# A change to a kernel

A Trainium2 kernel in raw Bass. Each change is traced through the code before it is run; then its result is given, and at the end why.

## The inputs

From the reference program:

~~~python
D_MODEL = 1024
BATCH = 1
SEQ = 512
DEPTH = 1
HEAD_DIM = 64
NSA_HEADS = 8
NSA_KV_HEADS = 2
SWA_HEADS = 8
SWA_KV_HEADS = 2
N_HEADS = NSA_HEADS + SWA_HEADS
MIX_WIDTH = N_HEADS * HEAD_DIM
CMP_LEN = 32
CMP_STRIDE = 16
CMP_HIDDEN = 128
SEL_LEN = 64
N_SEL = 16
NSA_WINDOW = 512
NSA_Q_BLOCK = 64
SWA_WINDOW = 128
SWA_Q_BLOCK = 128
D_FF = 2816
CONV_W = 3
PLE_DIM = 256
RMS_EPS = 1e-6
NEG_INF = -1e30
FORCE_BONUS = 1e6
NSA_Q_W = NSA_HEADS * HEAD_DIM
NSA_KV_W = NSA_KV_HEADS * HEAD_DIM
NSA_GATE_W = 3 * NSA_HEADS
SWA_Q_W = SWA_HEADS * HEAD_DIM
SWA_KV_W = SWA_KV_HEADS * HEAD_DIM
IN_SPLITS = [NSA_Q_W] + [NSA_KV_W] * 6 + [NSA_GATE_W, SWA_Q_W, SWA_KV_W, SWA_KV_W]
IN_WIDTH = sum(IN_SPLITS)
IN_SPLIT_POINTS = [int(v) for v in np.cumsum(IN_SPLITS)[:-1]]
DEPTH_2 = 2
CTX_LEN = 256
GRID_W = 64
N_MIXERS = 2
N_LAYERS_A = (DEPTH_2 + 1) // 2
N_LAYERS_B = DEPTH_2 // 2
BRANCH_WIDTH = D_MODEL
DA_HEAD_DIM = 64
DA_HEADS = BRANCH_WIDTH // (2 * DA_HEAD_DIM)
def setup_inputs(seed=0):
    out = dict(first_inputs(seed))
    for name, value in second_inputs(seed + 1).items():
        if name != "x":
            out[name + "_2"] = value
    return out
def setup_inputs(seed=0):
    import zlib
    import numpy as np
    out = dict(_drawn_inputs(seed))
    spreads = {}
    factors = {'cmp_pe_k': 8.0,
     'cmp_pe_v': 5.615,
     'attn_post_g': 3.562,
     'mlp_pre_g': 3.393,
     'conv_b': 8.0,
     'mlp_post_g': 5.152,
     'ada_b_2': 4.837,
     'pre_g_2': 3.731,
     'post_g_2': 4.706,
     'a_lambda_2': 3.996,
     'a_subln_g_2': 6.148,
     'b_qk_g_2': 8.0}
    for name, (base, spread) in spreads.items():
        noise = np.random.default_rng([zlib.crc32(name.encode()), seed]).standard_normal(out[name].shape)
        drawn = base * np.exp(spread * noise) if base else spread * noise
        out[name] = __import__('jax').numpy.asarray(drawn.astype(out[name].dtype))
    for name, factor in factors.items():
        out[name] = (out[name] * factor).astype(out[name].dtype)
    return out
~~~

## The kernel

This version passes the check below. Parts that the changes do not touch are left out, as marked.

~~~python
import math
from contextlib import ExitStack, contextmanager
import numpy as np
import concourse.bass as bass
from concourse import mybir
F32 = mybir.dt.float32
F32R = mybir.dt.float32r
I32 = mybir.dt.int32
ALU = mybir.AluOpType
ACT = mybir.ActivationFunctionType
AX = mybir.AxisListType
P = 128
S = 512
C = 256
D = 1024
KD = D // P
TX, TC = S // P, C // P
TA = TX + TC
HD = 64
GD = 128
GROUPS, PER_G = 2, 4
NCMP, CMP_W = 31, 32
CMP_L, CMP_ST = 32, 16
PE_IN = 256
FF = 2816
KF = FF // P
# ... lines 27 to 33 left out
NSA_BIAS_W = S + TX * CMP_W
SWA_BIAS_W = 2 * P
# ... lines 36 to 44 left out
class Counter:
    def __init__(self, prog, name, start=0):
        self.h = prog.ctx.enter_context(prog.nc.semaphore(name))
# ... lines 48 to 53 left out
class Engine:
    def __init__(self, prog, e, name, compute=True):
        self.e, self.seen = e, {}
        self.settled = prog.ctx.enter_context(prog.nc.semaphore(name + "_settled"))
        self.done = Counter(prog, name + "_done", HEAD) if compute else None
        if compute:
            e.sem_inc(self.done.h, HEAD)
        prog.engines.append(self)
    def wait(self, *marks):
        for m in marks:
            if m is None:
                continue
            if isinstance(m, (list, tuple)):
                self.wait(*m)
                continue
            fixed = m.loop is None or m.coeff == 0 or not m.loop.active
            key = (m.sem.name, fixed)
            const = m.value() if fixed else m.const
            if self.seen.get(key, -1) >= const:
                continue
            self.seen[key] = const
            self.e.wait_ge(m.sem.h, m.value())
    def mark(self, instr):
        return self.done.inc(instr)
    def settle(self):
        self.e.sem_inc(self.settled, 1)
    def last(self):
        return Mark(self.done, self.done.const, self.done.coeff, self.done.loop)
# ... lines 82 to 85 left out
    def set(self, *marks):
        self.marks, self.fresh = [m for m in marks if m is not None], True
    def get(self):
        loop = self.prog.loop_now
        if loop is None or self.fresh:
            return list(self.marks)
        before = []
        for cname, off in self.prog.counts.get((loop.name, self.name), []):
            c = self.prog.by_name(cname)
            before.append(Mark(c, loop.base[cname] + off - c.coeff, c.coeff, loop))
        return list(self.marks) + before
# ... lines 97 to 99 left out
class Prog:
    def __init__(self, nc, ctx, counts):
        self.nc, self.ctx, self.counts = nc, ctx, counts
# ... lines 103 to 110 left out
    def meet(self):
        engines = (self.pe, self.act, self.dve)
        for a in engines:
            a.wait(*[b.last() for b in engines])
    @contextmanager
    def loop(self, name, n):
# ... lines 117 to 133 left out
        for x in self.lasts:
            if x.fresh:
                self.counts[(name, x.name)] = [(m.sem.name, m.const - start[m.sem.name]) for m in x.marks if m.loop is loop]
# ... lines 137 to 140 left out
class Weights:
    def __init__(self, prog):
        self.p = prog
        c, nc = prog.ctx, prog.nc
        self.raw = c.enter_context(nc.sbuf_tensor("w_raw", [P, 2, 2, 512], F32))
        self.hi = c.enter_context(nc.sbuf_tensor("w_hi", [P, 2, KD, 512], F32R))
        self.lo = c.enter_context(nc.sbuf_tensor("w_lo", [P, 2, KD, 512], F32R))
# ... lines 148 to 150 left out
        self.ready = [[Last(prog, f"w_ready{s}_{q}") for q in range(KD // 2)] for s in range(2)]
        self.turn = 0
    def push(self, sources, row0=0, chunks=KD, gain=None):
        p, slot = self.p, self.turn
        self.turn = 1 - self.turn
        width = max(c0 + n for c0, n, _ in sources)
        for q in range(0, chunks, 2):
# ... lines 158 to 166 left out
            if gain is not None:
                p.pool.wait(gain[1])
# ... lines 169 to 183 left out
    def release(self, mark):
        self.w.tile_read[self.slot].set(mark)
# ... lines 186 to 189 left out
def split(prog, hi, lo, ps, ready, free=None, scale=None, twin=None):
    act, dve = prog.act, prog.dve
    act.wait(ready, free)
    a = act.mark(act.e.activation(hi, ps, ACT.Copy, scale=1.0 if scale is None else scale))
    if twin is not None:
        a = act.mark(act.e.copy(twin, ps))
    dve.wait(a)
    if scale is not None:
        b = dve.mark(dve.e.scalar_tensor_tensor(lo, ps, scale, hi, ALU.mult, ALU.subtract))
    else:
        b = dve.mark(dve.e.tensor_tensor(lo, ps, hi, ALU.subtract))
    return a, b
class Kernel:
    def __init__(self, nc, ins, outs, counts):
        self.nc, self.ins, self.outs = nc, ins, outs
        self.ctx = ExitStack()
# ... lines 206 to 208 left out
    def sb(self, ctx, name, shape, dt=F32, side="left"):
        return ctx.enter_context(self.nc.sbuf_tensor(name, shape, dt, side=side))
    def load(self, out, src, sem=None):
# ... lines 212 to 223 left out
    def rsqrt(self, out, ssq, count, ready):
        dve, n = self.p.dve, out.shape[-1]
        t = self.newton[:, 0:n]
        def step(instr):
            m = dve.mark(instr)
            dve.wait(m)
            return m
        dve.wait(ready, dve.last())
        step(dve.e.tensor_scalar(ssq, ssq, 1.0 / count, EPS, ALU.mult, ALU.add))
        step(dve.e.tensor_scalar(t.bitcast(I32), ssq.bitcast(I32), 1, None, ALU.logical_shift_right))
        step(dve.e.tensor_scalar(out.bitcast(I32), t.bitcast(I32), -1, 0x5F3759DF, ALU.mult, ALU.add))
        for _ in range(3):
            step(dve.e.scalar_tensor_tensor(t, out, -0.5, out, ALU.mult, ALU.mult))
            step(dve.e.tensor_tensor(t, t, ssq, ALU.mult))
            m = step(dve.e.scalar_tensor_tensor(out, t, 1.5, out, ALU.add, ALU.mult))
        return m
    def turn_tile(self, row, t, cols, banks, ready, gain=None, shift=None, tmp=None):
        p = self.p
        pe, act, dve = p.pe, p.act, p.dve
        hi, lo = (x[:, :, t * P:(t + 1) * P] for x in cols)
        per = KD // 2
        for g, b in enumerate(banks):
# ... lines 246 to 251 left out
            src = self.ps[:, b, :].rearrange("p (k n) -> p k n", k=per)
# ... lines 253 to 256 left out
            act.wait(m, self.tmp_read[g] if shift is not None else None)
# ... lines 258 to 273 left out
    def squares(self, halves, junk, i, ready):
        act = self.p.act
        act.wait(ready)
        for hf in range(2):
            m = act.mark(act.e.activation(junk[:, hf * 512:(hf + 1) * 512], halves[hf], ACT.Square,
                                          accum_out=self.halves[:, hf, i:i + 1]))
        return m
    def inverse_rms(self, i0, i1, ready):
        dve = self.p.dve
        dve.wait(ready)
        m = dve.mark(dve.e.tensor_tensor(self.stat[:, 0, i0:i1], self.halves[:, 0, i0:i1], self.halves[:, 1, i0:i1], ALU.add))
        return self.rsqrt(self.stat[:, 1, i0:i1], self.stat[:, 0, i0:i1], D, m)
    def scale_rows(self, out, x, i, ready):
        act = self.p.act
        act.wait(ready)
        return act.mark(act.e.activation(out, x, ACT.Copy, scale=self.stat[:, 1, i:i + 1]))
    def normed_adder(self, x, gain, y, loaded, rows, store):
        p = self.p
        act, dve = p.act, p.dve
        xs, normed, y_read = {}, {}, {}
        def squares_of_x(t):
            return self.squares((x[:, t, 0:512], x[:, t, 512:D]), rows[:, t, :], 2 * t + 3, xs[t])
        def add(t, banks, done):
# ... lines 297 to 302 left out
            if before:
                normed[t - 1] = self.scale_rows(rows[:, t - 1, :], x[:, t - 1, :], 2 * t + 1, r)
            dve.wait(r, loaded[t])
            for hf in range(2):
                c = slice(hf * 512, (hf + 1) * 512)
                a = dve.mark(dve.e.scalar_tensor_tensor(yt[:, c], v[hf], self.stat[:, 1, 2 * t:2 * t + 1], gain(t)[:, c],
# ... lines 309 to 313 left out
        def last():
            t = max(xs)
            m = squares_of_x(t)
# ... lines 317 to 323 stand in the diff
                ready[t + 1] = turn_in(t + 1)
            banks = [2 * (t % 2) + nh if beside is None else nh for nh in range(2)]
            done = []
            for nh in range(2):
                done.append(self.rows_product(cols, weights[nh], KD, t, banks[nh], 0, 512, ready[t]))
                weights[nh].release(done[nh])
                if beside is not None:
                    beside(t, nh, banks[nh], done[nh])
                if t >= 2 and nh == 0:
                    turn_out(t - 2)
# ... lines 334 to 341 stand in the diff
        for k in range(chunks):
            p.pe.wait(tile.ready(k))
            m = three(p.pe.e, self.ps[:, bank, out_c0:out_c0 + n],
                      (cols[0][:, k0 + k, t * P:(t + 1) * P], cols[1][:, k0 + k, t * P:(t + 1) * P]),
                      tile.hl(k, c0, n), start and k == 0, stop and k == chunks - 1)
        return p.pe.mark(m)
    def cols_product(self, cols, tile, chunks, bank, c0, ready, n=S):
# ... lines 349 to 355 left out
    def attention(self, units, st, pbuf, ptbuf, wide, filler=None):
# ... lines 357 to 360 left out
        scored, weights, turned, valued, posted = {}, {}, {}, {}, {}
        def banks(b0, n, w):
            return ([b0, b0 + 1], w // 2) if w > 512 else ([b0 if wide else b0 + n % 2], w)
        def view(bs, rows, cols):
            return self.ps[0:rows, bs[0]:bs[0] + 2, 0:cols] if len(bs) == 2 else self.ps[0:rows, bs[0], 0:cols]
        def folded(x, bs):
            return x.rearrange("p (a b) -> p a b", a=2) if len(bs) == 2 else x
# ... lines 368 to 373 stand in the diff
                    m = pe.e.matmul(self.ps[:, b, 0:cols], q, k(u["k0"] + c * cols, u["k0"] + (c + 1) * cols),
                                    start=i == 0, stop=i == len(u["qk"]) - 1)
            scored[n] = pe.mark(m)
        def softmax(n):
            u = units[n]
            bs, cols = banks(S0, n, u["w"])
            sc, s, pr = view(bs, P, cols), st[:, n % 4, :], pbuf[:, n % n_p, 0:u["w"]]
            dve.wait(scored[n])
            if u["bias"] is not None:
                dve.wait(u.get("bias_ready"))
                dve.settle()
                a = dve.mark(dve.e.tensor_tensor_reduce(sc, sc, u["bias"], 1.0, u.get("init", 3e38), ALU.add, ALU.min,
# ... lines 386 to 398 left out
        def turn(n):
            u = units[n]
            nk, kw = -(-u["w"] // P), min(P, u["w"])
            bs, cols = banks(T0, n, nk * P)
            pe.wait(weights[n], [self.bank[b].get() for b in bs])
            for j in range(nk):
                c = j * P
                m = pe.e.transpose(self.ps[0:kw, bs[c // cols], c % cols:c % cols + P],
                                   pbuf[:, n % n_p, c:c + kw], self.ident[:, :])
            m = pe.mark(m)
            act.wait(m, valued.get(n - n_pt))
            turned[n] = act.mark(act.e.copy(folded(ptbuf[0:kw, n % n_pt, 0:nk * P], bs), view(bs, kw, cols)))
            for b in bs:
                self.bank[b].set(turned[n])
        def values(n):
            u = units[n]
            nk, kw, vw = -(-u["w"] // P), min(P, u["w"]), u["vw"]
# ... lines 416 to 422 left out
            dve.wait(valued[n], weights[n])
# ... lines 424 to 447 left out
    def build(self):
        nc, p, ins, ctx = self.nc, self.p, self.ins, self.ctx
        self.n_loads, self.stores = 0, []
        self.ps = ctx.enter_context(nc.psum_tensor("ps", [P, 8, 512], F32))
        self.bank = [Last(p, f"bank{b}") for b in range(8)]
        self.w = Weights(p)
        self.ident = self.sb(ctx, "ident", [P, P])
# ... lines 455 to 460 left out
        self.stat = self.sb(ctx, "stat", [P, 2, 20])
        self.squares_y = self.sb(ctx, "squares_y", [P, TX, 2])
# ... lines 463 to 477 left out
        self.x_dram = nc.dram_tensor("x_scratch", [P, TX, D], F32).ap()
# ... lines 479 to 493 left out
        with ExitStack() as s_mod:
            with ExitStack() as s:
                h = self.sb(s, "h_hi", [P, KD, S], F32R, "right"), self.sb(s, "h_lo", [P, KD, S], F32R, "right")
                h_ready = self.block_one_attention(h, s)
# ... lines 498 to 501 left out
            lx, gain = self.block_one_down(x, y, s)
            h6_stack = ExitStack()
            h = (self.sb(h6_stack, "h6_hi", [P, KD, TA * P], F32R), self.sb(h6_stack, "h6_lo", [P, KD, TA * P], F32R))
            h_ready = self.block_one_gate(x, y, lx, gain, h)
# ... lines 506 to 515 left out
        p, ins = self.p, self.ins
# ... lines 517 to 526 left out
    def attention_groups(self, s, h, orow):
        p, nc, ins = self.p, self.nc, self.ins
        pe, act, dve, pool = self.engines4
        w_in = ins["w_in"]
        sb = lambda n, sh, dt=F32: self.sb(s, n, sh, dt)
        w1 = [sb(f"cmp_w1_{n}", [P, 16, P]) for n in "kv"]
        w2 = [sb(f"cmp_w2_{n}", [P, HD]) for n in "kv"]
# ... lines 534 to 547 left out
        junk = pbuf[:, 1:3, :].rearrange("p a n -> p (a n)")
# ... lines 549 to 562 left out
        pe.wait(wg_ready, h_ready, self.bank[0].get())
# ... lines 564 to 579 left out
        klo = sb("k_lo", [P, 2, S], F32R)
# ... lines 581 to 586 left out
        bias = sb("alibi", [P, PER_G, NSA_BIAS_W + SWA_BIAS_W])
# ... lines 588 to 597 left out
        with p.loop("groups", GROUPS) as g:
# ... lines 599 to 682 left out
            for e in range(PER_G):
                for t in range(TX):
# ... lines 685 to 688 left out
                    for j in range(2):
                        c = HD * (1 + j)
                        units.append(dict(
                            qk=qk(e, t, lambda a, b, j=j: khh[:, j, a:b], lambda a, b, j=j: klo[0:HD, j, a:b]), k0=0,
                            w=(t + 1) * P, bias=bias[:, e, (TX - 1 - t) * P:S], vw=HD,
                            v=lambda k, c=c: v[:, k, c:c + HD], post=nsa_post(e, t, 1 + j)))
            for e in range(PER_G):
                for t in range(TX):
                    k0 = max(0, t - 1)
                    w = (t + 1 - k0) * P
                    units.append(dict(
                        qk=qk(4 + e, t, lambda a, b: khh[:, 2, a:b], lambda a, b: klo[HD:P, 0, a:b]), k0=k0 * P, w=w,
                        bias=bias[:, e, NSA_BIAS_W + SWA_BIAS_W - w:NSA_BIAS_W + SWA_BIAS_W], vw=HD,
# ... lines 702 to 705 left out
    def gelu_small(self, hid, x, ready):
# ... lines 707 to 715 left out
        dve.wait(b, self.p.pe.last())
# ... lines 717 to 721 left out
    def modulation_block(self, layer, j):
        act, dve = self.p.act, self.p.dve
        src = self.ins["ada_w_2"][layer].rearrange("(k p) n -> p k n", p=P)
# ... lines 725 to 734 left out
        for k in range(KD):
            load(k + self.n_pieces - 1)
            i = k % self.n_pieces
            dve.wait(loaded[k], self.csil_ready, self.acc_read.get() if k == 0 else dve.last())
# ... lines 739 to 747 left out
    def modulation_sum(self, layer, j, bank):
        pe, dve = self.p.pe, self.p.dve
        pe.wait(self.acc_ready.get(), self.bank[bank].get(), self.const_ready)
        for stream in range(2):
            for c in range(4):
                m = pe.e.matmul(self.ps[:, bank, 4 * stream + c:4 * stream + c + 1], self.acc[:, stream, c * P:(c + 1) * P],
                                self.ones[:, 0:1], start=True, stop=True)
        m = pe.mark(m)
        self.acc_read.set(m)
        dve.wait(m)
        b = dve.mark(dve.e.tensor_tensor(self.mod[:, 2 * layer:2 * layer + 2, bass.ds(j * 4, 4)],
                                         self.ps[:, bank, 0:8].rearrange("p (s c) -> p s c", s=2),
                                         self.adab[:, layer:layer + 1, bass.ds(j * 4, 4)].to_broadcast([P, 2, 4]), ALU.add))
        self.bank[bank].set(b)
    def modulation_end(self, layer, bank):
        pe, dve = self.p.pe, self.p.dve
        stored = []
        for stream in range(2):
            m, n = self.mod[:, 2 * layer + stream, :], 2 * layer + stream
            dve.wait(dve.last())
            dve.mark(dve.e.scalar_tensor_tensor(m[:, KD:2 * KD], m[:, KD:2 * KD], 1.0, self.gx[:, 2 + layer, :], ALU.add, ALU.mult))
            a = dve.mark(dve.e.tensor_tensor(m[:, 2 * KD:3 * KD], m[:, 2 * KD:3 * KD], self.postg[:, layer, :], ALU.mult))
            if n == 3:
                continue
            pe.wait(a, self.bank[bank].get())
            t = pe.mark(pe.e.transpose(self.ps[0:KD, bank, 0:P], m[:, 2 * KD:3 * KD], self.ident[:, :]))
            dve.wait(t, self.acc_read.get())
            turned = self.acc[0:KD, stream, 0:P]
            a = dve.mark(dve.e.tensor_copy(turned, self.ps[0:KD, bank, 0:P]))
            self.bank[bank].set(a)
            stored.append(self.store(self.gate_dram[n, :].rearrange("(k p) -> k p", k=KD), turned, a))
        self.acc_read.set(*stored)
    def project_out(self, s, h, rows):
        p, ins = self.p, self.ins
        act, dve = p.act, p.dve
        x = self.sb(s, "x2", [P, TX, D])
        gain = self.sb(s, "post1", [P, D])
        y = self.sb(s, "y2", [P, 2, D])
        lx = [self.load(gain[:, :], self.row(ins["attn_post_g"]))]
# ... lines 787 to 795 left out
        add, last, normed = self.normed_adder(x, lambda t: gain, y, [[lx[0], m] for m in lx[1:]], rows, store)
        def turn_in(t):
            return self.turn_tile(rows[:, t, :], t, h, (4, 5), start)
        def turn_out(t):
            out[t] = self.turn_tile(rows[:, t, :], t, h, (6, 7), normed[t], gain=self.gx[:, 1, :])
        self.tiles_product(TX, h, w, turn_in, add, last, turn_out)
        for _ in mod:
# ... lines 803 to 808 left out
        self.gated = self.sb(s, "g_hi", [P, KF, S], F32R), self.sb(s, "g_lo", [P, KF, S], F32R)
# ... lines 810 to 812 left out
    def block_one_down(self, x, y, s_x):
        p, ins = self.p, self.ins
        act = p.act
        self.modulation_end(0, 4)
        gain = self.sb(s_x, "post4", [P, D], F32, "right")
        lx = [self.load(gain[:, :], self.row(ins["mlp_post_g"]))]
        lx += [self.load(x[:, t, :], self.x_dram[:, t, :]) for t in range(TX)]
        square = self.squares_y
        with self.s_gated as s:
            parts = (8, 6, 4, 4)
            with p.loop("w_down", 2) as nh:
# ... lines 824 to 837 stand in the diff
                    half = y[:, t, bass.ds(nh * 512, 512)]
                    act.settle()
                    act.mark(act.e.activation(half, self.ps[:, t, :], ACT.Square, accum_out=square[:, t, bass.ds(nh, 1)]))
                    act.wait(act.last())
# ... lines 842 to 848 stand in the diff
        p, ins = self.p, self.ins
        pe, act, dve, pool = self.engines4
        conv = self.sb(s, "conv_wb", [P, 4, KF])
        lc = [self.load(conv[:, 0:3, :], ins["conv_w"]), self.load(conv[:, 3, :], ins["conv_b"])]
# ... lines 853 to 855 left out
        act.wait(lc)
        dve.wait(lc)
        pe.wait(h_ready)
        def tile(col, col_u, j, b0, mod=None, steps=(0, 0), summed=None):
            w = self.w.push([(0, FT, ins["w_gate_up"][:, col]), (FT, FT, ins["w_gate_up"][:, col_u])])
# ... lines 861 to 866 left out
            for e in range(2):
# ... lines 868 to 874 left out
                for r in (1, 0):
                    d = 2 - r
                    dve.wait(a, dve.last())
# ... lines 878 to 905 left out
    def block_one_gate(self, x, y, lx, gain, h):
        p, ins = self.p, self.ins
        pe, act, dve = p.pe, p.act, p.dve
        KP = PE_IN // P
        with ExitStack() as s:
            prow, pcol = self.sb(s, "p_rows", [P, TX, PE_IN]), self.sb(s, "p_cols", [P, KP, S])
            wp = self.sb(s, "w_ple", [P, KP, D])
            th = self.sb(s, "gate_tanh", [P, 2, 512])
            ctx = self.sb(s, "ctx5", [P, TC, D])
            junk, tmp = self.sb(s, "junk5", [P, D]), self.sb(s, "tmp5", [P, 2, 512])
            lp = [self.load(prow[:, :, :], ins["p"].rearrange("(t p) d -> p t d", p=P)),
# ... lines 917 to 937 stand in the diff
                m = dve.mark(dve.e.tensor_tensor(x[:, t, :], x[:, t, :], y[:, t, :], ALU.add))
                return self.turn_tile(x[:, t, :], t, h, (4, 5), m)
            def beside(t, nh, bank, done):
                pe.wait(pcol_ready, self.bank[2 + nh].get())
                for k in range(KP):
                    m = pe.e.matmul(self.ps[:, 2 + nh, :], pcol[:, k, t * P:(t + 1) * P], wp[:, k, nh * 512:(nh + 1) * 512],
                                    start=k == 0, stop=k == KP - 1)
                m = pe.mark(m)
                act.wait(done, th_read[nh].get())
                a = act.mark(act.e.activation(th[:, nh, :], self.ps[:, bank, :], ACT.Tanh, scale=0.5))
# ... lines 948 to 953 left out
                dve.wait(done)
                xs[t] = dve.mark(dve.e.scalar_tensor_tensor(half, th[:, nh, :], 0.5, half, ALU.mult, ALU.add))
                th_read[nh].set(xs[t])
                if t >= 2 and nh == 1:
                    turn_out(TX + t - 2)
            def norm_x(t):
                m = self.squares((x[:, t, 0:512], x[:, t, 512:D]), y[:, t, :], t, xs[t])
                r = self.inverse_rms(t, t + 1, m)
                normed[t] = self.scale_rows(y[:, t, :], x[:, t, :], t, r)
            def add(t, banks, done):
                self.store(self.x_dram[:, t, :], x[:, t, :], xs[t])
                if t > 0:
                    norm_x(t - 1)
            def turn_out(t):
# ... lines 968 to 980 stand in the diff
    def ctx_in(self):
        return self.ins["ctx_2"].rearrange("(t p) d -> p t d", p=P)
    def second_block(self, h, h_ready):
        p, ins = self.p, self.ins
        act, dve = p.act, p.dve
        with ExitStack() as s:
            rows = self.sb(s, "rows6", [P, TA, D])
            with ExitStack() as s2:
                self.differential_heads(s2, h, h_ready, rows)
                p.meet()
            with ExitStack() as s2:
                x, gain = self.sb(s2, "x7", [P, TA, D]), self.sb(s2, "post7", [P, 2, D])
# ... lines 993 to 995 left out
                lx = [self.load(x[:, t, :], self.x_dram[:, t, :]) for t in range(TX)]
                lx += [self.load(x[:, TX:TA, :], self.ctx_in())] * TC
                w = [self.w.push([(0, 512, ins["w_out_2"][0][:, nh * 512:(nh + 1) * 512])],
                                 gain=(self.gsub[:, 1:2], self.gsub_ready)) for nh in range(2)]
                start = dve.last()
# ... lines 1001 to 1004 left out
                add, last, normed = self.normed_adder(x, lambda t: gain[:, t // TX, :], y, [[lg, m] for m in lx], rows, store)
                def turn_in(t):
                    return self.turn_tile(rows[:, t, :], t, h, (4, 5), start)
# ... lines 1008 to 1017 stand in the diff
        n = x.shape[1]
        shape = [P, n, half]
        dve.wait(ready, dve.last())
# ... lines 1021 to 1024 left out
        m = dve.mark(dve.e.tensor_tensor(t2[:, :, half:2 * half], x[:, :, 0:half], a[:, :, half:2 * half].to_broadcast(shape), ALU.mult))
        dve.wait(m)
        return dve.mark(dve.e.tensor_tensor(out, out, t2, ALU.add)), m
    def differential_heads(self, s, h, h_ready, orow):
# ... lines 1029 to 1035 stand in the diff
        qst, khh = sb("q6", [P, 2, 2, T6], F32R), sb("k6_hi", [P, 2, 2, T6], F32R)
        klo = sb("k6_lo", [P, 2, T6], F32R)
        v = sb("v6", [P, 2, TA, P])
        zg = sb("z6", [P, 2, TA, P])
# ... lines 1040 to 1043 left out
        pbuf, ptbuf = sb("p6", [P, 1, T6]), sb("pt6", [P, 2, T6])
        rot_read = Last(p, "rot_read6")
        prepared = [Last(p, f"head_prepared{b}") for b in range(2)]
        attended = [Last(p, f"head_attended{b}") for b in range(2)]
# ... lines 1048 to 1053 left out
                                                    lamb[:, (2 * j + 1) * HD:(2 * j + 2) * HD], 1.0, 0.0,
                                                    ALU.mult, ALU.add, lam[:, j:j + 1]))
        act.wait(m)
        a = act.mark(act.e.activation(lam[:, 2:4], lam[:, 0:2], ACT.Exp))
# ... lines 1058 to 1066 stand in the diff
                for j in range(2):
                    m = pe.e.transpose(self.ps[:, TB, j * 256 + e * P:j * 256 + (e + 1) * P],
                                       rot[:, 2 * j:2 * j + 2, :].rearrange("p a n -> p (a n)"), self.ident[:, :])
                m = pe.mark(m)
                rot_read.set(m)
                if e == 1:
                    c0, c1 = (t - 1) * P, (t + 1) * P
                    for sub in range(2):
                        hi, lo = (slice(0, HD), slice(HD, P)) if sub == 0 else (slice(HD, P), slice(0, HD))
                        q = self.ps[sub * HD:(sub + 1) * HD, TB, 0:256]
                        k = self.ps[sub * HD:(sub + 1) * HD, TB, 256:512]
                        _, l = split(p, qst[hi, b, sub, c0:c1], qst[lo, b, sub, c0:c1], q, m, None, scale=-(HD ** -0.5))
                        split(p, khh[hi, b, sub, c0:c1], klo[hi, b, c0:c1], k, m, l, twin=khh[lo, b, sub, c0:c1])
                    self.bank[TB].set(act.last(), dve.last())
            roped = {}
            act.wait(attended[b].get())
# ... lines 1083 to 1090 stand in the diff
                    if k == KD - 1:
                        m = pe.mark(m)
                    if k == 3 and t > 0:
                        turn(t - 1)
                    yield
# ... lines 1096 to 1100 left out
                if t >= TX:
                    act.wait(rot_read.get())
                    a = act.mark(act.e.copy(r, x))
                va = act.mark(act.e.copy(v[:, b, t, :], self.ps[:, bank, 256:384]))
                if t < TX:
                    a, _ = self.rope(r, rot2[:, :, :], x, cos[:, t, :], sin[:, t, :], HD // 2, [va, rot_read.get()])
                dve.wait(va)
                d = dve.mark(dve.e.scalar_tensor_tensor(zg[:, b, t, :], zg[:, b, t, :], 1.0, z, ALU.add, ALU.mult))
                self.bank[bank].set(va, d)
                roped[t] = a
            tile.release(m)
            yield
            turn(TA - 1)
            prepared[b].set(act.last(), dve.last())
        def attend(hd, b, filler):
            def post(t, sub):
                def f(o, s_):
                    a = dve.mark(dve.e.reciprocal(s_[:, 3:4], s_[:, 1:2]))
# ... lines 1119 to 1123 left out
                    dst = orow[:, t, bass.ds(hd * P, P)]
                    a = dve.mark(dve.e.scalar_tensor_tensor(dst, o, s_[:, 4:5], o1[:, :], ALU.mult, ALU.add))
                    act.wait(a, act.last())
# ... lines 1127 to 1129 left out
            units = []
            for t in (0, 4, 1, 5, 2, 3):
                for sub in range(2):
                    q0, hi = t * P, slice(sub * HD, (sub + 1) * HD)
                    units.append(dict(
                        qk=[(qst[:, b, sub, q0:q0 + P], lambda a0, a1, sub=sub: khh[:, b, sub, a0:a1]),
                            (qst[hi, b, sub, q0:q0 + P], lambda a0, a1, hi=hi: klo[hi, b, a0:a1])],
                        k0=0 if t < TX else S, w=T6 if t < TX else C, bias=None, vw=P,
                        v=lambda k: v[:, b, k, :], post=post(t, sub)))
# ... lines 1139 to 1145 stand in the diff
                pass
            r = self.rsqrt(ss[:, 1, 0:TA], ss[:, 0, 0:TA], P, act.last())
            dve.wait(r)
            for t in range(TA):
# ... lines 1150 to 1165 stand in the diff
        T6 = TA * P
        with ExitStack() as s2:
            sb = lambda n, sh, dt=F32: self.sb(s2, n, sh, dt)
            cos, sin = sb("cos_b", [P, TX, GD // 2]), sb("sin_b", [P, TX, GD])
            gq, gk = sb("gq", [P, GD]), sb("gk", [P, GD])
            khi, klo = sb("k8_hi", [P, 2, T6], F32R), sb("k8_lo", [P, 2, T6], F32R)
            v = sb("v8", [P, TA, 256])
            qhi, qlo = sb("q8_hi", [P, 2, 2, S], F32R), sb("q8_lo", [P, 2, 2, S], F32R)
# ... lines 1174 to 1177 left out
            junk = sb("junk8", [P, GD])
            pbuf, ptbuf = sb("p8", [P, 1, T6]), sb("pt8", [P, 2, T6])
            small = [self.load(cos[:, :, :], ins["cos_b"]), self.load(sin[:, :, :], ins["sin_b"]),
                     self.load(gq[:, :], self.row(ins["b_qk_g_2"][0:GD])),
                     self.load(gk[:, :], self.row(ins["b_qk_g_2"][GD:2 * GD]))]
            dve.wait(small)
# ... lines 1184 to 1191 stand in the diff
                    dve.wait(r, g_ready)
                    u = t - 1 + e
                    for a in range(2):
                        dst = raw if u < TX else rot
                        m = dve.mark(dve.e.scalar_tensor_tensor(dst[:, e, a, :], raw[:, e, a, :], ss[:, 1, 2 * e + a:2 * e + a + 1],
                                                                gain[:, :], ALU.mult, ALU.mult))
                    if u < TX:
                        m, _ = self.rope(rot[:, e, :, :], rot2[:, :, :], raw[:, e, :, :], cos[:, u, :], sin[:, u, :], GD // 2, m)
                    raw_read.set(m)
                    return m
                def turn(t, roped):
                    pe.wait(roped, self.bank[TB].get())
                    for e in range(2):
                        for a in range(2):
                            m = pe.e.transpose(self.ps[:, TB, (2 * e + a) * P:(2 * e + a + 1) * P], rot[:, e, a, :], self.ident[:, :])
                    m = pe.mark(m)
# ... lines 1208 to 1214 stand in the diff
                    if k in (1, 2):
                        return rope(t, k - 1, r)
                    if k == 5:
                        turn(t, r)
                    return r
# ... lines 1220 to 1227 stand in the diff
                        if k == KD - 1:
                            m = pe.mark(m)
                        if t % 2 == 0 and t > 0:
                            r = beside(t - 1, k, r)
                        yield
                    e = t % 2
                    act.wait(m, raw_read.get())
                    c = act.mark(act.e.copy(raw[:, e, :, :], self.ps[:, bank, 0:256].rearrange("p (a n) -> p a n", a=2)))
                    for a in range(2):
                        act.wait(act.last(), dve.last() if a + e == 0 else None)
                        c = act.mark(act.e.activation(junk[:, :], self.ps[:, bank, a * GD:(a + 1) * GD], ACT.Square,
# ... lines 1239 to 1241 left out
                for k in range(6):
                    r = beside(nt - 1, k, r)
                    yield
            def values(t, bank, done):
                return [act.mark(act.e.copy(v[:, t, :], self.ps[:, bank, 256:512]))]
            def silu(pair):
                def f(t, bank, done):
                    z, dst = self.ps[:, bank, 256:512], orow[:, t, pair * 256:(pair + 1) * 256]
                    a = act.mark(act.e.activation(dst, z, ACT.Tanh, scale=0.5))
                    dve.wait(a)
                    return a, dve.mark(dve.e.scalar_tensor_tensor(dst, dst, 1.0, z, ALU.add, ALU.mult))
                return f
            def push(pair):
                c = pair * 256
# ... lines 1256 to 1262 stand in the diff
                    def f(o, s_):
                        a = dve.mark(dve.e.tensor_scalar(s_[:, 3:4], s_[:, 1:2], 2.0, None, ALU.mult))
                        dve.wait(a)
                        a = dve.mark(dve.e.reciprocal(s_[:, 4:5], s_[:, 3:4]))
                        dve.wait(a)
                        dst = orow[:, t, pair * 256 + e * GD:pair * 256 + (e + 1) * GD]
                        return dve.mark(dve.e.scalar_tensor_tensor(dst, o, s_[:, 4:5], dst, ALU.mult, ALU.mult))
                    return f
                units = []
                for e in range(2):
# ... lines 1273 to 1299 stand in the diff
            p.meet()
        with ExitStack() as s2:
            x, gain = self.sb(s2, "x9", [P, TX, D]), self.sb(s2, "post9", [P, D])
            y = self.sb(s2, "y9", [P, 2, D])
            lg = self.load(gain[:, :], self.row(self.gate_dram[2, :]))
            lx = [self.load(x[:, t, :], self.x_dram[:, t, :]) for t in range(TX)]
            w = [self.w.push([(0, 512, ins["w_out_2"][1][:, nh * 512:(nh + 1) * 512])]) for nh in range(2)]
            start = dve.last()
            out = self.outs["out"].rearrange("(t p) d -> p t d", p=P)
            def turn_in(t):
                return self.turn_tile(orow[:, t, :], t, h, (4 + 2 * (t % 2), 5 + 2 * (t % 2)), start)
            def store(t, ready):
                self.store(out[:, t, :], x[:, t, :], ready)
            add, _, _ = self.normed_adder(x, lambda t: gain, y, [[lg, m] for m in lx], None, store)
# ... lines 1314 to 1332 left out
    for name, hd in (("a", HD), ("b", GD)):
# ... lines 1334 to 1363 left out
def program(nc, arrays, counts):
    ins = {n: nc.dram_tensor("in_" + n, a.shape, mybir.dt.from_np(a.dtype), kind="ExternalInput").ap()
# ... lines 1366 to 1374 left out
    for _ in range(2):
# ... lines 1376 to 1379 left out
~~~

## The check

Each version is built for the chip and then run in the instruction-level simulator with its race detector on. The run must end, and the outputs must be finite and agree with the reference within bounds. A version can fail by a data race, a semaphore race, a deadlock, NaN or inf, wrong values, a read of memory that it has not written, or a refusal by the build. The simulator fills memory that was never written with NaN and refuses most reads of bytes that still belong to an earlier tile.

## Change 1, to the kernel above

~~~diff
--- before.py
+++ after.py
@@ -317,7 +317,7 @@
             r = self.inverse_rms(2 * t + 3, 2 * t + 4, m)
             normed[t] = self.scale_rows(rows[:, t, :], x[:, t, :], 2 * t + 3, r)
         return add, last, normed
-    def tiles_product(self, nt, cols, weights, turn_in, add, last, turn_out, beside=None):
+    def tiles_product(self, nt, cols, weights, turn_in, add, last, turn_out, beside=None, ahead=None):
         ready = {0: turn_in(0)}
         for t in range(nt):
             if t + 1 < nt:
@@ -334,8 +334,15 @@
             add(t, banks, done)
         if last is not None:
             turn_out(nt - 2)
+            early = ahead() if ahead is not None else None
             last()
             turn_out(nt - 1)
+            return early
+    def products_ahead(self, cols, tile, where, ready):
+        return {t: (b, self.rows_product(cols, tile, KD, t, b, 0, 512, ready[t])) for t, b in where}
+    def head_tile(self, hd):
+        w_in = self.ins["a_w_in_2"][0]
+        return self.w.push([(P * j, P, w_in[:, bass.ds(hd * P + j * D, P)]) for j in range(4)])
     def rows_product(self, cols, tile, chunks, t, bank, c0, n, ready, out_c0=0, start=True, stop=True, k0=0, fresh=True):
         p = self.p
         p.pe.wait(ready, self.bank[bank].get() if start and fresh else None)
@@ -368,6 +375,7 @@
         def scores(n):
             u = units[n]
             bs, cols = banks(S0, n, u["w"])
+            pe.wait(u.get("ready"))
             for c, b in enumerate(bs):
                 pe.wait(self.bank[b].get())
                 for i, (q, k) in enumerate(u["qk"]):
@@ -824,14 +832,16 @@
                 k0 = 0
                 for i, c in enumerate(parts):
                     w = self.w.push([(0, 512, ins["w_down"][:, bass.ds(nh * 512, 512)])], row0=k0 * P, chunks=c)
-                    if i < 3:
-                        for _ in self.modulation_block(1, nh * 3 + i):
-                            pass
-                    done = [self.rows_product(self.gated, w, c, t, t, 0, 512, None, start=k0 == 0, stop=k0 + c == KF, k0=k0)
-                            for t in range(TX)]
+                    done = []
+                    for t in range(TX):
+                        done.append(self.rows_product(self.gated, w, c, t, t, 0, 512, None, start=k0 == 0,
+                                                      stop=k0 + c == KF, k0=k0))
+                        if t == 0 and i > 0:
+                            self.modulation_sum(1, nh * 3 + (i - 1), 4)
+                        if t == 0 and i < 3:
+                            for _ in self.modulation_block(1, nh * 3 + i):
+                                pass
                     w.release(done[-1])
-                    if i < 3:
-                        self.modulation_sum(1, nh * 3 + i, 4)
                     k0 += c
                 for t in range(TX):
                     act.wait(done[t])
@@ -842,7 +852,10 @@
                     act.settle()
                     m = act.mark(act.e.activation(half, self.ps[:, t, :], ACT.Copy))
                     self.bank[t].set(m)
-            self.modulation_end(1, 4)
+            p.dve.wait(act.last())
+            y0 = TA + 2
+            a = p.dve.mark(p.dve.e.tensor_tensor(self.stat[:, 0, y0:y0 + TX], square[:, :, 0], square[:, :, 1], ALU.add))
+            self.rsqrt(self.stat[:, 1, y0:y0 + TX], self.stat[:, 0, y0:y0 + TX], D, a)
             p.meet()
         return lx, gain
     def gate_up(self, s, h, h_ready, ghi, glo):
@@ -917,21 +930,32 @@
                   self.load(wp[:, :, :], ins["w_ple"].rearrange("(k p) n -> p k n", p=P))]
             lc = self.load(ctx[:, :, :], self.ctx_in())
             w = [self.w.push([(0, 512, ins["w_ple_gate"][:, nh * 512:(nh + 1) * 512])]) for nh in range(2)]
-            for k in range(KP):
-                pe.wait(lp, self.bank[6 + k].get())
-                for t in range(TX):
-                    m = pe.e.transpose(self.ps[:, 6 + k, t * P:(t + 1) * P], prow[:, t, k * P:(k + 1) * P], self.ident[:, :])
-                act.wait(pe.mark(m))
-                pcol_ready = act.mark(act.e.copy(pcol[:, k, :], self.ps[:, 6 + k, :]))
-                self.bank[6 + k].set(pcol_ready)
+            pcol_ready = []
+            def turn_p():
+                for k in range(KP):
+                    pe.wait(lp, self.bank[6 + k].get())
+                    for t in range(TX):
+                        m = pe.e.transpose(self.ps[:, 6 + k, t * P:(t + 1) * P], prow[:, t, k * P:(k + 1) * P], self.ident[:, :])
+                    act.wait(pe.mark(m))
+                    pcol_ready.append(act.mark(act.e.copy(pcol[:, k, :], self.ps[:, 6 + k, :])))
+                    self.bank[6 + k].set(pcol_ready[-1])
+                self.modulation_end(1, 6)
+            def norm_context():
+                for t in range(TC):
+                    i = TX + t
+                    m = self.squares((ctx[:, t, 0:512], ctx[:, t, 512:D]), junk, i, [lc, act.last()])
+                r = self.inverse_rms(TX, TA, m)
+                for t in range(TC):
+                    normed[TX + t] = self.scale_rows(ctx[:, t, :], ctx[:, t, :], TX + t, [r, act.last()])
             normed, out, xs = {}, {}, {}
             th_read = [Last(p, f"tanh_read{i}") for i in range(2)]
-            dve.wait(act.last())
             y0 = TA + 2
-            a = dve.mark(dve.e.tensor_tensor(self.stat[:, 0, y0:y0 + TX], self.squares_y[:, :, 0], self.squares_y[:, :, 1], ALU.add))
-            y_stat = self.rsqrt(self.stat[:, 1, y0:y0 + TX], self.stat[:, 0, y0:y0 + TX], D, a)
             def turn_in(t):
-                dve.wait(y_stat, lx[0], lx[1 + t])
+                if t == 1:
+                    turn_p()
+                if t == 2:
+                    norm_context()
+                dve.wait(lx[0], lx[1 + t])
                 a = dve.mark(dve.e.scalar_tensor_tensor(y[:, t, :], y[:, t, :], self.stat[:, 1, y0 + t:y0 + t + 1], gain[:, :],
                                                         ALU.mult, ALU.mult))
                 dve.wait(a)
@@ -968,13 +992,10 @@
                 row = y[:, t, :] if t < TX else ctx[:, t - TX, :]
                 gain, shift = self.modulated(0, t)
                 out[t] = self.turn_tile(row, t, h, (6, 7), normed[t], gain=gain, shift=shift, tmp=tmp)
-            for t in range(TC):
-                i = TX + t
-                m = self.squares((ctx[:, t, 0:512], ctx[:, t, 512:D]), junk, i, [lc, act.last()])
-            r = self.inverse_rms(TX, TA, m)
-            for t in range(TC):
-                normed[TX + t] = self.scale_rows(ctx[:, t, :], ctx[:, t, :], TX + t, [r, act.last()])
-            self.tiles_product(TX, h, w, turn_in, add, lambda: norm_x(TX - 1), turn_out, beside)
+            self.first_head = self.head_tile(0)
+            def ahead():
+                return self.products_ahead(h, self.first_head, [(0, 0), (1, 1), (2, 2), (TX, 3), (TX + 1, 4)], out)
+            self.ahead = self.tiles_product(TX, h, w, turn_in, add, lambda: norm_x(TX - 1), turn_out, beside, ahead)
             dve.wait(self.stores)
             p.meet()
         return out[TX - 1]
@@ -1008,10 +1029,13 @@
                 def turn_out(t):
                     g, shift = self.modulated(1, t)
                     out[t] = self.turn_tile(rows[:, t, :], t, h, (6, 7), normed[t], gain=g, shift=shift, tmp=tmp)
-                self.tiles_product(TA, h, w, turn_in, add, last, turn_out)
+                kv = self.w.push([(0, 512, ins["b_w_in_2"][0][:, D:D + 512])])
+                def ahead():
+                    return self.products_ahead(h, kv, [(t, t) for t in range(TX)], out)
+                done = self.tiles_product(TA, h, w, turn_in, add, last, turn_out, None, ahead)
                 dve.wait(self.stores)
                 p.meet()
-            self.grouped(s, h, out[TA - 1], rows)
+            self.grouped(s, h, out[TA - 1], rows, kv, done)
             p.meet()
     def rope(self, out, t2, x, cos, sin, half, ready):
         dve = self.p.dve
@@ -1029,7 +1053,6 @@
         p, ins = self.p, self.ins
         pe, act, dve, pool = self.engines4
         sb = lambda n, sh, dt=F32: self.sb(s, n, sh, dt)
-        w_in = ins["a_w_in_2"][0]
         T6 = TA * P
         cos, sin = sb("cos_a", [P, TX, HD // 2]), sb("sin_a", [P, TX, HD])
         lam = sb("lam", [P, 4])
@@ -1058,9 +1081,7 @@
         dve.wait(a)
         lam_ready = dve.mark(dve.e.tensor_scalar(lam[:, 0:1], lam[:, 3:4], LAM_INIT, lam[:, 2:3], ALU.subtract, ALU.subtract))
         GB, TB = 5, 7
-        def push(hd):
-            return self.w.push([(P * j, P, w_in[:, bass.ds(hd * P + j * D, P)]) for j in range(4)])
-        def prepare(b, tile):
+        def prepare(b, tile, early=()):
             def turn(t):
                 e = t % 2
                 pe.wait(roped[t], self.bank[TB].get() if e == 0 else None)
@@ -1083,8 +1104,13 @@
             dve.wait(attended[b].get())
             for t in range(TA):
                 bank = GB + t % 2
-                pe.wait(h_ready, self.bank[bank].get())
-                for k in range(KD):
+                if t in early:
+                    bank, m = early[t]
+                    if t > 0:
+                        turn(t - 1)
+                else:
+                    pe.wait(h_ready, self.bank[bank].get())
+                for k in range(KD if t not in early else 0):
                     pe.wait(tile.ready(k))
                     m = three(pe.e, self.ps[:, bank, :], (h[0][:, k, t * P:(t + 1) * P], h[1][:, k, t * P:(t + 1) * P]),
                               tile.hl(k, 0, 512), k == 0, k == KD - 1)
@@ -1139,7 +1165,7 @@
             pe.wait(prepared[b].get())
             steps = iter(()) if filler is None else filler
             def fill(n):
-                for _ in range(7 if n == 0 else 4):
+                for _ in range(7 if n == 0 else 4 if n < 2 * TA - 1 else 2 if n < 2 * TA else KD):
                     next(steps, None)
             self.attention(units, st, pbuf, ptbuf, True, fill)
             for _ in steps:
@@ -1150,16 +1176,16 @@
                 o = orow[:, t, bass.ds(hd * P, P)]
                 m = dve.mark(dve.e.scalar_tensor_tensor(o, o, ss[:, 1, t:t + 1], zg[:, b, t, :], ALU.mult, ALU.mult))
             attended[b].set(m, pe.last())
-        tiles = [push(0), push(1)]
-        for _ in prepare(0, tiles[0]):
+        tiles = [self.first_head, self.head_tile(1)]
+        for _ in prepare(0, tiles[0], self.ahead):
             pass
         with p.loop("diff_heads", 3) as i:
             for e in range(2):
-                push(i * 2 + (2 + e))
+                self.head_tile(i * 2 + (2 + e))
                 attend(i * 2 + e, e, prepare(1 - e, tiles[1 - e]))
         attend(6, 0, prepare(1, tiles[1]))
         attend(7, 1, None)
-    def grouped(self, s, h, h_ready, orow):
+    def grouped(self, s, h, h_ready, orow, kv_tile, kv_done):
         p, ins = self.p, self.ins
         pe, act, dve, pool = self.engines4
         w_in = ins["b_w_in_2"][0]
@@ -1184,8 +1210,8 @@
             g_ready = dve.mark(dve.e.tensor_scalar(gq[:, :], gq[:, :], -(GD ** -0.5), None, ALU.mult))
             GB, TB = 5, 7
             raw_read, rot_read = Last(p, "raw_read8"), Last(p, "rot_read8")
-            attended = [None, None]
-            def prepare(tile, nt, gain, hi, lo, free, second):
+            attended, made = [None, None], [{}, {}]
+            def prepare(tile, nt, gain, hi, lo, free, second, early=(), made=None):
                 def norm(t):
                     return self.rsqrt(ss[:, 1, :], ss[:, 0, :], GD, [act.last(), rot_read.get()])
                 def rope(t, e, r):
@@ -1208,7 +1234,10 @@
                     rot_read.set(m)
                     src = self.ps[:, TB, :].rearrange("p (e a n) -> p a e n", e=2, a=2)
                     h_, l_ = (x[:, :, (t - 1) * P:(t + 1) * P].rearrange("p a (e n) -> p a e n", e=2) for x in (hi, lo))
-                    self.bank[TB].set(*split(p, h_, l_, src, m, free))
+                    parts = split(p, h_, l_, src, m, free)
+                    self.bank[TB].set(*parts)
+                    if made is not None:
+                        made[t - 1] = made[t] = parts
                 def beside(t, k, r):
                     if k == 0:
                         return norm(t)
@@ -1220,8 +1249,14 @@
                 r = None
                 for t in range(nt):
                     bank = GB + t % 2
-                    pe.wait(h_ready, self.bank[bank].get())
-                    for k in range(KD):
+                    if t in early:
+                        bank, m = early[t]
+                        for k in range(6 if t % 2 == 0 and t > 0 else 0):
+                            r = beside(t - 1, k, r)
+                        yield
+                    else:
+                        pe.wait(h_ready, self.bank[bank].get())
+                    for k in range(KD if t not in early else 0):
                         pe.wait(tile.ready(k))
                         m = three(pe.e, self.ps[:, bank, :], (h[0][:, k, t * P:(t + 1) * P], h[1][:, k, t * P:(t + 1) * P]),
                                   tile.hl(k, 0, 512), k == 0, k == KD - 1)
@@ -1256,7 +1291,7 @@
                 return self.w.push([(0, 256, w_in[:, c:c + 256]), (256, 256, w_in[:, c + D + 512:c + D + 768])])
             def prepare_pair(pair, tile):
                 b = pair % 2
-                return prepare(tile, TX, gq, qhi[:, b, :, :], qlo[:, b, :, :], attended[b], silu(pair))
+                return prepare(tile, TX, gq, qhi[:, b, :, :], qlo[:, b, :, :], attended[b], silu(pair), made=made[b])
             def attend(pair, filler):
                 g, b = pair // 2, pair % 2
                 def post(t, e):
@@ -1273,27 +1308,29 @@
                     for t in range(TX):
                         q = [x[:, b, e, t * P:(t + 1) * P] for x in (qhi, qlo)]
                         kk = [(lambda a0, a1, x=x: x[:, g, a0:a1]) for x in (khi, klo)]
-                        units.append(dict(qk=[(q[0], kk[0]), (q[0], kk[1]), (q[1], kk[0])], k0=0, w=T6, bias=None, vw=P,
+                        units.append(dict(qk=[(q[0], kk[0]), (q[0], kk[1]), (q[1], kk[0])], ready=made[b][t], k0=0, w=T6, bias=None, vw=P,
                                           v=lambda k: v[:, k, g * GD:(g + 1) * GD],
                                           post=post(t, e)))
-                pe.wait(act.last(), dve.last())
+                pe.wait(kv_made)
                 steps = iter(()) if filler is None else filler
                 def fill(n):
-                    for _ in range(5):
+                    for _ in range(5 if n < 2 * TX - 1 else 1 if n < 2 * TX else KD):
                         next(steps, None)
                 self.attention(units, st, pbuf, ptbuf, True, fill)
                 for _ in steps:
                     pass
                 attended[b] = pe.last()
-            kv = prepare(self.w.push([(0, 512, w_in[:, D:D + 512])]), TA, gk, khi, klo, None, values)
-            for _ in range(TA * KD + 1):
+            kv = prepare(kv_tile, TA, gk, khi, klo, None, values, kv_done)
+            for _ in range((TA - len(kv_done)) * KD + len(kv_done) + 1):
                 next(kv)
             first = prepare_pair(0, push(0))
             for _ in range(KD):
                 next(first)
-            for gen in (kv, first):
-                for _ in gen:
-                    pass
+            for _ in kv:
+                pass
+            kv_made = [act.last(), dve.last()]
+            for _ in first:
+                pass
             n_pairs = D // 256
             for pair in range(n_pairs):
                 attend(pair, prepare_pair(pair + 1, push(pair + 1)) if pair + 1 < n_pairs else None)
~~~

### Trace

1. Hunks in order.
   - `tiles_product` gains `ahead`, called between `turn_out(nt - 2)` and `last()`. `products_ahead` and `head_tile` are new; the latter pushes a 512-wide tile.
   - `scores` waits on `u.get("ready")`.
   - `w_down` loop: the modulation sum of part i-1 comes after the first product of part i, on bank 4, using `acc`.
   - End of `block_one_down`: the y statistics go into `stat` columns 8..11, and `modulation_end(1, 4)` leaves.
   - `block_one_gate`: the p transposes, `modulation_end(1, 6)` and the context norm move into `turn_in(1)` and `turn_in(2)`.
   - `self.first_head = self.head_tile(0)` stands before `tiles_product`, and products go ahead into banks 0..4.
   - `second_block`: `kv = self.w.push(...)` before `tiles_product`, with products ahead into banks 0..3.
   - `differential_heads` takes `first_head` and `self.ahead`; its fill counts change.
   - `grouped` takes `kv` and `done`, and gains `made` and `kv_made` inside.

2. `w_down` loop, parts (8, 6, 4, 4). i=0: product t=0, then block 0. i=1: product, sum 0, then block 1. i=2: sum 1, block 2. i=3: sum 2, no block. Sums run on indices nh*3+0..2, three per half, as before. `acc` is read by sum i-1 before block i overwrites it: the sum sets `acc_read`, and the block waits for `self.acc_read.get() if k == 0`. Products use banks 0..3 and the sum uses bank 4, so no open accumulation group is touched.

3. Removed waits. `dve.wait(act.last())` moves with the y sum into `block_one_down`. `y_stat` is dropped from `turn_in`. Does anything order the `stat` read? The rsqrt is DVE work before `p.meet()`, where each engine waits for `b.last()` of all three, itself included. Columns 8..11 are within the 20, and the context norm uses 4..5 and `norm_x` 0..3. Ordered by the meet.

4. `turn_p`. `turn_in(1)` is called in iteration t=0 before `beside(0, ...)`, so the `pcol_ready` list has two marks when `pe.wait(pcol_ready, ...)` is reached; `Engine.wait` recurses on lists. `modulation_end(1, 6)` waits for `self.bank[6].get()`, set by the copy, and for `acc_read`. Its transpose writes 8 partitions of bank 6 and its DVE copy sets the bank. The gate store is issued before `dve.wait(self.stores)`; whether `store` appends to that list is in left-out lines, though the gate load comes much later. `normed` is assigned after the `def` of `norm_context` but before the call.

5. `norm_context`, at t=1: squares wait for `lc` and `act.last()`, DVE waits for the squares, ACT waits for `r`. Every wait names an instruction emitted earlier, so no cycle appears. `normed[4]` and `normed[5]` exist when `beside` at t=2 and t=3 calls `turn_out(4)` and `turn_out(5)`.

6. Ahead in the gate: `[(0, 0), (1, 1), (2, 2), (4, 3), (5, 4)]`. `out[0]`, `out[1]` come from the loop, `out[4]`, `out[5]` from `beside`, and `out[2]` from `turn_out(nt - 2)` just before. Each product waits for its bank's `get()`. The remaining `turn_out(3)` uses banks 6 and 7. In `prepare`, tile 3 takes bank 6, with `get()`. PSUM is in order here.

7. Weight slots. How many tiles can be live? `w_hi` and `w_lo` are `[P, 2, KD, 512]`, and `push` does `slot = self.turn; self.turn = 1 - self.turn`: two slots. In the gate, the two `w_ple_gate` pushes take slots s and 1-s. `self.head_tile(0)` is the third push and takes slot s again. At that point `tiles_product` has not been emitted, so no product has read `w[0]` and `weights[0].release(done[0])` has not run.

8. Could push wait for the coming release? `release` does `self.w.tile_read[self.slot].set(mark)`, and a wait can only name marks already made. `tile_read[s]` still holds the mark of an older tile, from before this `w[0]`. The push body is partly left out, but it emits engine work at once (`p.pool.wait(gain[1])` inside the q loop) and its result is used directly, so it is no generator. All 8 chunks of 512 columns in slot s become columns of `a_w_in_2`.

9. What does the PE then wait for in `rows_product(cols, weights[0], ...)`? `tile.ready(k)` is in left-out lines, but its behaviour follows from the `diff_heads` loop: `self.head_tile(i * 2 + (2 + e))` discards its result and `tiles[1 - e]` serves the later heads, so the object must look up the current marks of its slot in `self.ready[s][q]`. These are now the marks of `first_head`. The PE therefore waits until head 0's weights stand in slot s, then reads them.

10. Is it a race instead? All PE reads of slot s follow the newer writes. The older tile's reads are covered by the old release. The second write against the first tile's own hi/lo split goes through the two-deep `raw` ring, whose reuse must wait for its readers; those lines are left out, but nothing printed makes that order fail. So the overwriting is ordered and simply of the wrong content. A snapshot of marks in the tile would make it a race, but step 9 speaks against that.

11. Effect: for nh=0 and t=0..3, bank `2*(t%2)` holds h times columns of `a_w_in_2` head 0 instead of `w_ple_gate[:, 0:512]`. The tanh of that multiplies the per-layer embedding in `x[:, t, 0:512]`. It is finite and wrong, stored to `x_dram` and carried to the output.

12. Second place: `w` for `w_out_2` takes two slots, and `kv = self.w.push(...)` before `tiles_product` overwrites `w[0]`. The first 512 columns of the attention output for all 6 row tiles are then formed from `b_w_in_2` columns. That is a second large error in the residual. After the loop of `tiles_product` the early products themselves read the right tile, and `head_tile(1)` goes to the released slot.

13. The rest. `kv` steps: four early tiles yield once each, two normal ones 8 times, plus 1, giving 21 = (6-4)*8+4+1. `made[b]` is filled for t=0..3 by the turns at t=1 and t=3 before `attend` builds its units. `kv_made` is taken once `kv` has run out. `early=()` makes `t in early` false for other heads. No new allocation appears.

14. Weighing: the third push into a two-slot ring ahead of the first tile's use is certain on every schedule and occurs twice. Waits are all met, the data is finite, and the memory was written. The forecast is finite wrong values, with a data race as the lesser possibility through the unseen lines of push and `ready`.

Verdict before the run: it gives wrong values (chance of passing: 5 in 100).

### Result

The version failed with a data race.

~~~text
RaceCondition: Single-core race (core 0)
WRITE(w_hi) without proper synchronization with prior op READ(w_hi) which is PE instruction #3784, but this WRITE is only synchronized with PE instructions through #3781.
Prior Instruction I-8932 :  PE Matmult out=[dt.float32@ps_set+3072:[[4096, 128], [1, 512]]] in=[dt.float32r@w_hi_set+6144:[[8192, 128], [1, 512]], dt.float32r@h6_lo_set+3456:[[6144, 128], [1, 128]]] start_tensor_calc=False stop_tensor_calc=False tile_size=(128, 128) tile_position=(0, 0) 
Current Instruction I-9135 :  PL TensorScalarPtr out=[dt.float32r@w_hi_set+6144:[[8192, 128], [1, 1024]]] in=[dt.float32@w_raw_set:[[2048, 128], [1, 1024]], 1, 0] op0=AluOpType.mult reverse0=False op1=AluOpType.add reverse1=False apply_transpose=False is_tensor_scalar_addr=False is_scalar_tensor_tensor=False is_tensor_tensor_scan=False negate_second_output=False  update:S[pool_done]++1
~~~

## Trying a fix

The earlier access is a PE read of `w_hi` at 6144 = 4096 + 4*512: slot 1, chunk 4. `h6_lo` at 3456 = 4*768 + 384 is row tile 3, and 3072 is bank 6, so this is tile 3's product in `prepare`. The Pool write takes chunks 4 and 5 of that slot, likely from the `head_tile` after it. With `early`, `m` at `tile.release(m)` is the ahead mark of tile 5, made before tile 3's product; #3781, before #3784, does not cover the read. The new `bank, m = early[t]` set this off. The release needs a PE mark after tile 3; `pe.last()` there is one. The same slot is also misused by `first_head` and `kv`, pushed third before `w[0]` is read (trace steps 7 and 12); both belong inside `ahead`.

~~~diff
--- before.py
+++ after.py
@@ -993,6 +993,6 @@
                 gain, shift = self.modulated(0, t)
                 out[t] = self.turn_tile(row, t, h, (6, 7), normed[t], gain=gain, shift=shift, tmp=tmp)
-            self.first_head = self.head_tile(0)
             def ahead():
+                self.first_head = self.head_tile(0)
                 return self.products_ahead(h, self.first_head, [(0, 0), (1, 1), (2, 2), (TX, 3), (TX + 1, 4)], out)
             self.ahead = self.tiles_product(TX, h, w, turn_in, add, lambda: norm_x(TX - 1), turn_out, beside, ahead)
@@ -1030,11 +1030,11 @@
                     g, shift = self.modulated(1, t)
                     out[t] = self.turn_tile(rows[:, t, :], t, h, (6, 7), normed[t], gain=g, shift=shift, tmp=tmp)
-                kv = self.w.push([(0, 512, ins["b_w_in_2"][0][:, D:D + 512])])
                 def ahead():
-                    return self.products_ahead(h, kv, [(t, t) for t in range(TX)], out)
+                    self.kv_tile = self.w.push([(0, 512, ins["b_w_in_2"][0][:, D:D + 512])])
+                    return self.products_ahead(h, self.kv_tile, [(t, t) for t in range(TX)], out)
                 done = self.tiles_product(TA, h, w, turn_in, add, last, turn_out, None, ahead)
                 dve.wait(self.stores)
                 p.meet()
-            self.grouped(s, h, out[TA - 1], rows, kv, done)
+            self.grouped(s, h, out[TA - 1], rows, self.kv_tile, done)
             p.meet()
     def rope(self, out, t2, x, cos, sin, half, ready):
@@ -1135,5 +1135,5 @@
                 self.bank[bank].set(va, d)
                 roped[t] = a
-            tile.release(m)
+            tile.release(pe.last() if early else m)
             yield
             turn(TA - 1)
~~~

At the release `pe.last()` is the mark of `turn(4)`, emitted after tile 3's product, so the next push to that slot waits for every read. Inside `ahead` every product of `w[0]` and `w[1]` has been emitted and released, so the third push waits for the right mark and both residuals keep their own weights. Slot parity and allocations stay the same, and each new wait names earlier work. A fault in left-out lines, or in the moved modulation work, may still be hidden. Chance of passing: 77 in 100.

The patched version passed the check.

The run confirms the patched version as a whole; no run tested the moved pushes or the release alone, and it was not run on a chip. The release cures the race. #3781 should not be taken for the ahead mark of tile 5: if the message numbers PE instructions one by one, the products of chunks 0 to 3 of tile 3 alone put more than three between that mark and #3784, so some other wait brought Pool as far as #3781, still short of the read. `pe.last()` also waits for the transposes of `turn(4)`, slightly more than the last weight read needs. The pushes inside `ahead` now follow the loop of `tiles_product`; the products ahead remain.

## Why change 1 failed

The next push into a slot must be ordered after the last read of the tile that stands there. `release` hands over the mark for that, so the mark must cover the last read unless another wait of the push does. The push's own wait is in left-out lines; the message shows that nothing covered this read. A mark of any later matmul or transpose serves, because the Trainium skill has matmuls complete in program order.

Before the change `m` at `tile.release(m)` was always the mark of the highest row tile's own product, which was also the last one issued.

The skill calls unsynchronised access by independent engines a real hazard. A chip could lose head 0's weights mid-product (not run).

The trace in hindsight. No step visited `tile.release(m)`. Step 13 looked only at `early=()` for other heads, and step 12 stopped at `head_tile(1)`, whose slot is soundly released by `weights[1].release`. It did not go on to the push after that, which takes head 0's slot. Running `prepare(0, tiles[0], self.ahead)` through t=3, 4, 5 shows `m` replaced twice by older marks. Step 14's "Waits are all met" assumed that a met wait is also a sufficient one. Step 11 also names the wrong bank: the gate passes `beside`, so `banks` gives `nh`, which is bank 0 for every t at nh=0, and not `2*(t%2)`. The verdict did not turn on that.

Steps 7 to 12 found a different fault. The message does not name it, and its finite wrong values remain likely but were not seen in a run. The patched version does not have it, because both pushes now stand inside `ahead()`, after the loop's releases. Ranking it first gave the forecast of wrong values. The "lesser possibility" of a race in step 14 pointed at push and `ready`, not at the release.

To carry over. When some products of a shared tile move ahead of a loop, check that the mark given to `release` still covers the last read issued; the mark of the highest loop index need not.
